# A change to a kernel

A Trainium2 kernel in Tile for eight cores. Each change is traced through the code before it is run; then its result is given, and at the end why.

## The inputs

From the reference program:

~~~python
D_MODEL = 1024
BATCH = 1
SEQ = 512
DEPTH = 2
GRID_W = 64
CTX_LEN = 256
N_MIXERS = 2
N_RET_LAYERS = (DEPTH + 1) // 2
N_CONV_LAYERS = DEPTH // 2
RET_HEADS = 4
RET_QK_DIM = D_MODEL // RET_HEADS
RET_V_DIM = 2 * RET_QK_DIM
RET_QK_TOTAL = RET_HEADS * RET_QK_DIM
RET_V_TOTAL = RET_HEADS * RET_V_DIM
RET_IN_DIM = 2 * RET_QK_TOTAL + 2 * RET_V_TOTAL
RET_CHUNK = 128
ROPE_AXES = (64, 96, 96)
ROPE_THETA = 10000.0
CONV_WIDTH = 31
N_EXPERTS = 64
TOP_K = 8
N_GROUPS = 8
TOPK_GROUPS = 4
EXPERT_DIM = 256
SHARED_DIM = 256
ROUTE_SCALE = 2.5
MOE_BLOCK = 128
NORM_EPS = 1e-6
LN_EPS = 1e-5
kernel_name = 'hybrid_retention_conformer_moe_dit'
_drawn_inputs = setup_float32
def setup_float32(seed: int = 0) -> dict:
    key = jax.random.key(0)
    ks = jax.random.split(key, 32)
    def nrm(k, shape, scale):
        return jax.random.normal(k, shape, jnp.float32) * scale
    D = D_MODEL
    p = 1.0 - 2.0 ** (-5.0 - np.arange(RET_HEADS))
    decay_base = jnp.asarray(np.log(p / (1.0 - p)), jnp.float32)
    return {
        'x': nrm(ks[0], (BATCH, SEQ, D), 1.0),
        'c': nrm(ks[1], (BATCH, D), 1.0),
        'ctx': nrm(ks[2], (BATCH, CTX_LEN, D), 1.0),
        'c_ctx': nrm(ks[3], (D,), 1.0),
        'mod_w': nrm(ks[4], (DEPTH, D, 6 * D), 0.5 * D ** -0.5),
        'mod_b': nrm(ks[5], (DEPTH, 6 * D), 0.02),
        'norms': 1.0 + nrm(ks[6], (DEPTH, 4, D), 0.05),
        'ret_w_in': nrm(ks[7], (N_RET_LAYERS, D, RET_IN_DIM), D ** -0.5),
        'ret_w_out': nrm(ks[8], (N_RET_LAYERS, RET_V_TOTAL, D), RET_V_TOTAL ** -0.5),
        'ret_decay': decay_base[None, None, :] + nrm(ks[9], (N_RET_LAYERS, 2, RET_HEADS), 0.1),
        'conv_w1': nrm(ks[10], (N_CONV_LAYERS, D, 2 * D), D ** -0.5),
        'conv_b1': nrm(ks[11], (N_CONV_LAYERS, 2 * D), 0.02),
        'conv_dw': nrm(ks[12], (N_CONV_LAYERS, CONV_WIDTH, D), CONV_WIDTH ** -0.5),
        'conv_b_dw': nrm(ks[13], (N_CONV_LAYERS, D), 0.02),
        'conv_ln_g': 1.0 + nrm(ks[14], (N_CONV_LAYERS, D), 0.05),
        'conv_ln_b': nrm(ks[15], (N_CONV_LAYERS, D), 0.02),
        'conv_w2': nrm(ks[16], (N_CONV_LAYERS, D, D), D ** -0.5),
        'conv_b2': nrm(ks[17], (N_CONV_LAYERS, D), 0.02),
        'moe_router': nrm(ks[18], (DEPTH, D, N_EXPERTS), D ** -0.5),
        'moe_bias': nrm(ks[19], (DEPTH, N_EXPERTS), 0.01),
        'moe_w1': nrm(ks[20], (DEPTH, N_EXPERTS, D, EXPERT_DIM), D ** -0.5),
        'moe_w3': nrm(ks[21], (DEPTH, N_EXPERTS, D, EXPERT_DIM), D ** -0.5),
        'moe_w2': nrm(ks[22], (DEPTH, N_EXPERTS, EXPERT_DIM, D), EXPERT_DIM ** -0.5),
        'shared_w1': nrm(ks[23], (DEPTH, D, SHARED_DIM), D ** -0.5),
        'shared_w3': nrm(ks[24], (DEPTH, D, SHARED_DIM), D ** -0.5),
        'shared_w2': nrm(ks[25], (DEPTH, SHARED_DIM, D), SHARED_DIM ** -0.5),
    }
def setup_float32(seed=0):
    import zlib
    import numpy as np
    out = dict(_drawn_inputs(seed))
    spreads = {}
    factors = {'conv_b1': 3.302, 'conv_ln_b': 3.652, 'conv_b2': 2.819}
    for name, (base, spread) in spreads.items():
        noise = np.random.default_rng([zlib.crc32(name.encode()), seed]).standard_normal(out[name].shape)
        drawn = base * np.exp(spread * noise) if base else spread * noise
        out[name] = __import__('jax').numpy.asarray(drawn.astype(out[name].dtype))
    for name, factor in factors.items():
        out[name] = (out[name] * factor).astype(out[name].dtype)
    return out
def setup_inputs():
    return {k: jnp.asarray(v).astype(jnp.bfloat16) for k, v in setup_float32(0).items()}
~~~

## The kernel

This version passes the check below. Parts that the changes do not touch are left out, as marked.

~~~python
import contextlib
import numpy as np
import concourse.bass as bass
import concourse.tile as tile
from concourse import mybir
BF = mybir.dt.bfloat16
F16 = mybir.dt.float16
F32 = mybir.dt.float32
I32 = mybir.dt.int32
U32 = mybir.dt.uint32
ALU = mybir.AluOpType
ACT = mybir.ActivationFunctionType
AX = mybir.AxisListType
RG = [list(range(8))]
EIGHT = ("core_a", "core_b", "hbm")
# ... lines 16 to 21 stand in the diff
        "ctx": (None, EIGHT, None),
        "c": (None, EIGHT),
        "c_ctx": (EIGHT,),
        "mod_w": (None, EIGHT, None),
        "ret_decay": (None, None, ("core_a", "core_b")),
        "ret_w_out": (None, EIGHT, None),
        "conv_dw": (None, None, EIGHT),
        "conv_b_dw": (None, EIGHT),
    }
def _rope_table():
    theta, axes, grid_w, t, l = 10000.0, (64, 96, 96), 64, 512, 256
    tok = np.arange(t)
    pos_lat = np.stack([np.full(t, l), tok // grid_w, tok % grid_w], -1).astype(np.float32)
    pos_ctx = np.stack([np.arange(l), np.zeros(l), np.zeros(l)], -1).astype(np.float32)
    pos = np.concatenate([pos_lat, pos_ctx], 0)
    parts = []
    for a, d in enumerate(axes):
        inv = np.float32(theta) ** (-np.arange(0, d, 2, dtype=np.float32) / np.float32(d))
        parts.append(pos[:, a : a + 1] * inv[None, :].astype(np.float32))
    ang = np.concatenate(parts, -1).astype(np.float32)
    return np.stack([np.cos(ang).T, np.sin(ang).T], 1).astype(np.float16)
def bc(ap, axis, n):
    t = ap.unsqueeze(axis)
    shape = list(t.shape)
    shape[axis] = n
    return t.to_broadcast(shape)
def kernel(tc, ins, outs):
    nc = tc.nc
    V, S, G, T, SY = nc.vector, nc.scalar, nc.gpsimd, nc.tensor, nc.sync
    out = outs[0]
    ins = {k: v[tuple(slice(None) for _ in v.shape)] for k, v in ins.items()}
    t_rope = nc.inline_tensor(np.ascontiguousarray(_rope_table()), name="rope_tab")
    t_pid = nc.inline_tensor(np.stack([np.arange(8), 8 * np.arange(8)], 1).astype(np.float32), name="pid_tab")
    t_tri = nc.inline_tensor((np.arange(64)[:, None] < np.arange(64)[None, :]).astype(np.float16), name="tri_tab")
    pair = (np.arange(8)[:, None] // 2 == np.arange(8)[None, :] // 2).astype(np.float32)
    t_hd = nc.inline_tensor(np.ascontiguousarray(pair[:, ::2]), name="head_tab")
    EN = mybir.EngineType
    st = contextlib.ExitStack()
    with st:
        st.enter_context(tc.manual_schedule(engines={EN.SP, EN.PE, EN.Pool, EN.Activation}))
        cst = st.enter_context(tc.tile_pool(name="cst", bufs=1))
# ... lines 63 to 66 left out
        psB = st.enter_context(tc.tile_pool(name="psB", bufs=3, space=bass.MemoryType.PSUM))
        dram = st.enter_context(tc.tile_pool(name="dram", bufs=2, space=bass.MemoryType.DRAM))
        def pa(shape=(128, 512), dt=F32):
            return psA.tile(list(shape), dt, tag="a", name="pa")
        def pb(shape=(128, 512), dt=F32):
            return psB.tile(list(shape), dt, tag="b", name="pb")
        def tt(o, a, b, op, eng=None):
            (eng or V).tensor_tensor(o, a, b, op)
        def exchange(*groups, behind=None):
            outs_ = [o for g in groups for o, _, _, _ in g]
            with tc.collective(replica_groups=RG, shared_outs=outs_, sems=len(groups)) as cc:
                incs = []
                for sem, g in zip(cc.sems, groups):
                    incs.append(
# ... lines 81 to 84 left out
                for sem, g, inc in zip(cc.sems, groups, incs):
                    cc.wait_inc(sem, inc, acquire=[o for o, _, _, _ in g])
# ... lines 87 to 96 left out
        def load(o, i):
# ... lines 98 to 103 left out
            paced.append(d)
        def free(o, i, eng=None):
            (eng or SY).dma_start(out=o, in_=i)
        def warm(n):
            ps = pa()
            for _ in range(n):
                T.matmul(ps[:], idh[:], zt[:, 0:512], start=True, stop=True)
        def table(name):
            S.preload_act_table_set(name)
        SILU, LNEXP = "silu_and_others", "natural_log_exp_and_others"
# ... lines 114 to 116 left out
        ep = early.enter_context(tc.tile_pool(name="early", bufs=1))
        table(LNEXP)
# ... lines 119 to 122 left out
        S.dma_start(out=cs[:, 0:1], in_=ins["c"].rearrange("a p -> p a"))
        S.dma_start(out=cs[:, 1:2], in_=ins["c_ctx"].unsqueeze(1))
# ... lines 125 to 127 left out
        G.memset(idf[:], 1.0)
        G.affine_select(idf[:], idf[:], [[1, 128]], ALU.is_equal, 0.0, base=0, channel_multiplier=-1)
        pid = SY.partition_id()
        pidg = G.partition_id()
# ... lines 132 to 148 left out
        S.dma_start(out=htab[:], in_=t_hd[:])
        trit = cst.tile([64, 64], F16, name="trit")
        S.dma_start(out=trit[:], in_=t_tri[:])
        def expert_parts(l, e, w, pid=pid):
            w1 = w[:, 0:2048].rearrange("p (k f) -> p k f", k=8)
            w3 = w[:, 2048:4096].rearrange("p (k f) -> p k f", k=8)
            w2 = w[:, 4096:6144].rearrange("p (c d) -> p c d", c=2)
            parts = []
            for t, nm, n in ((w1, "moe_w1", 8), (w3, "moe_w3", 8), (w2, "moe_w2", 2)):
                v = ins[nm][l].rearrange("e (k p) f -> e p k f", p=128)[bass.ds(pid * 8 + e, 1)]
                parts.append((t, v.rearrange("a p k f -> p (a k) f")))
# ... lines 160 to 165 left out
        def load_indirect(idx, w, which=(0, 1, 2)):
            for i in which:
                nm, k = (("moe_w1", 8), ("moe_w3", 8), ("moe_w2", 2))[i]
                G.indirect_dma_start(
                    w[:, i * 2048 : (i + 1) * 2048], None,
                    ins[nm].rearrange("l e (p k) f -> (l e p) (k f)", k=k),
# ... lines 172 to 192 left out
        G.memset(zt[:], 0.0)
# ... lines 194 to 203 left out
        eps6 = cst.tile([128, 1], F32, name="eps6")
        V.memset(eps6[:], 1e-6)
# ... lines 206 to 208 left out
        idh = cst.tile([128, 128], F16, name="idh")
        id_op = V.tensor_copy(idh[:], idf[:])
# ... lines 211 to 214 left out
        iota0 = cst.tile([128, 1], F32, name="iota0")
        onec = cst.tile([64, 1], F16, name="onec")
        V.memset(onec[:], 1.0)
        ones128 = cst.tile([128, 512], F16, name="ones128")
        V.memset(ones128[:], 1.0)
        ones64 = ones128[0:64, :]
        TW, CW = 896, 640
        Tt = ep.tile([128, TW], F32, name="Tt", tag="Tt")
        Ct = ep.tile([128, CW], F32, name="Ct")
        r0 = Tt
        r1 = ep.tile([128, TW], F32, name="r1")
        c0 = Ct
        c1 = ep.tile([128, CW], F32, name="c1")
        G.iota(r0[:], [[1, TW]], base=-384, channel_multiplier=-1, allow_small_or_imprecise_dtypes=True)
        G.iota(c0[:], [[1, CW]], base=128, channel_multiplier=-1, allow_small_or_imprecise_dtypes=True)
        iota1 = cst.tile([128, 1], F32, name="iota1")
        G.iota(iota1[:], [[0, 1]], base=1, channel_multiplier=1, allow_small_or_imprecise_dtypes=True)
        G.iota(iota0[:], [[0, 1]], base=0, channel_multiplier=1, allow_small_or_imprecise_dtypes=True)
        ejm = cst.tile([64, 8], F32, name="ejm")
        G.iota(ejm[:], [[-1, 8]], base=0, channel_multiplier=1, allow_small_or_imprecise_dtypes=True)
        e128 = cst.tile([64, 1], F32, name="e128")
        G.iota(e128[:], [[0, 1]], base=0, channel_multiplier=128, allow_small_or_imprecise_dtypes=True)
        sq = ep.tile([96, 1024], BF, name="sq", tag="xn")
        ssx = ep.tile([96, 1], F32, name="ssx")
        ssy = ep.tile([96, 1], F32, name="ssy")
        S.activation(sq[:, 576:1024], xt[:, 576:1024], ACT.Square, scale=1.0 / 32, accum_out=ssy[:])
# ... lines 241 to 267 stand in the diff
        mr1 = cst.tile([128, 8, 32], F32, name="mr1")
        xall = [ep.tile([128, 8, 4, 96], F16, name="xall%d" % i, tag="late%d" % i) for i in range(2)]
        exchange(
            [(mr1[:], ms1[:], "repeat", "R p f -> S p R f"), (xall[0][:], xnT[:, 0:4], "repeat", "R p k t -> S p R k t")],
            [(xall[1][:], xnT[:, 4:8], "repeat", "R p k t -> S p R k t")],
        )
        after(xnT[0:1, 7, 0:2])
        SY.dma_start(out=rope[:], in_=t_rope[:])
        SY.dma_start(out=wq, in_=win[:, :, bass.ds(hoff, 256)])
        SY.dma_start(out=wv[:], in_=win[:, :, bass.ds(pid * 256 + 2048, 256)])
        SY.dma_start(out=wg[:], in_=win[:, :, bass.ds(pid * 256 + 4096, 256)])
        after(xall[0][0:1, 0, 0, 0:2])
# ... lines 280 to 294 left out
        mtp = pa([128, 160], BF)
# ... lines 296 to 301 left out
        tp2 = pa([128, 8, 64], BF)
# ... lines 303 to 306 left out
        lg = cst.tile([128, 2], F32, name="lg")
        ab = cst.tile([128, 2], F32, name="ab")
        decf = cst.tile([128, 2], F32, name="decf")
        dec_op = V.tensor_copy(decf[:], dec[:])
        order(dec_op, xT_op)
        V.tensor_scalar(ab[:], decf[:], -1.0, None, ALU.mult)
        tt(ab[:], ab[:], decf[:], ALU.max)
        S.activation(ab[:], ab[:], ACT.Exp, scale=-1.0)
        S.activation(ab[:], ab[:], ACT.Ln, bias=1.0)
        V.tensor_scalar(lg[:], decf[:], 0.0, None, ALU.min)
        tt(lg[:], lg[:], ab[:], ALU.subtract)
        r1_op = V.tensor_scalar(r1[:], r0[:], -1.0, 0.0, ALU.mult, ALU.max)
        order(r1_op, xT_op)
# ... lines 320 to 332 stand in the diff
        A0 = cst.tile([128, 8, 2], F32, name="A0")
        V.scalar_tensor_tensor(A0[:], m0[:, 1, :, :], 1.0, bc(norm[:, 0, 0, :], 2, 2), ALU.add, ALU.mult)
# ... lines 335 to 347 stand in the diff
        kO = ep.tile([128, 768], F16, name="kO")
        qE = ep.tile([128, 512], F16, name="qE")
        qO = ep.tile([128, 512], F16, name="qO")
        def rope_proj(w, src, n, off, oE, oO, scale):
            raw = []
            for hf in range(2):
                ps = pa([128, n])
                for k in range(8):
                    T.matmul(
                        ps[:], w[:, k, :].rearrange("p (q two) -> p two q", two=2)[:, hf, :], src[:, k, :],
# ... lines 358 to 360 left out
                S.activation(r[:], ps[:], ACT.Copy, scale=scale)
                raw.append(r)
            co = rope[:, 0, off : off + n]
            si = rope[:, 1, off : off + n]
            a = ep.tile([128, n], F16, name="ra", tag="ra", bufs=2)
            b = ep.tile([128, n], F16, name="rb", tag="rb", bufs=2)
            tt(a[:], raw[0][:], co, ALU.mult)
            tt(b[:], raw[1][:], si, ALU.mult)
            tt(oE, a[:], b[:], ALU.subtract)
            a2 = ep.tile([128, n], F16, name="ra2", tag="ra", bufs=2)
            b2_ = ep.tile([128, n], F16, name="rb2", tag="rb", bufs=2)
            tt(a2[:], raw[0][:], si, ALU.mult)
            tt(b2_[:], raw[1][:], co, ALU.mult)
            tt(oO, a2[:], b2_[:], ALU.add)
# ... lines 375 to 380 stand in the diff
        vt = ep.tile([128, 6, 256], F16, name="vt", tag="late0")
        for j in range(6):
            ps = pa([128, 256])
            for k in range(8):
                lhs = u[:, k, j * 128 : (j + 1) * 128] if j < 4 else uc[:, k, (j - 4) * 128 : (j - 3) * 128]
                T.matmul(ps[:], lhs, wv[:, k, :], start=(k == 0), stop=(k == 7))
            S.copy(vt[:, j, :], ps[:])
        pT = ep.tile([128, 6, 512], F16, name="pT", tag="late1")
        for j in range(6):
            ps = pa()
            T.matmul(ps[:], kE[:, j * 128 : (j + 1) * 128], qE[:], start=True, stop=False)
            T.matmul(ps[:], kO[:, j * 128 : (j + 1) * 128], qO[:], start=False, stop=True)
# ... lines 393 to 396 left out
            tt(pT[:, j, :], ps[:], m, ALU.mult)
        sg = ep.tile([128, 2, 512], F16, name="sg", tag="sg")
        for c in range(2):
            ps = pa()
            for k in range(8):
                T.matmul(ps[:], wg[:, k, c * 128 : (c + 1) * 128], u[:, k, :], start=(k == 0), stop=(k == 7))
            S.activation(sg[:, c, :], ps[:], ACT.Silu)
# ... lines 404 to 406 left out
        ss = pb([1, 512])
# ... lines 408 to 416 left out
        for c in range(2):
            ps = pb()
            for j in range(6):
                T.matmul(ps[:], vt[:, j, c * 128 : (c + 1) * 128], pT[:, j, :], start=(j == 0), stop=(j == 5))
            tt(
                gt[:, c, :].rearrange("p (j s t) -> p s j t", s=8, j=4), ps[:].rearrange("p (s j t) -> p s j t", s=8, j=4),
# ... lines 423 to 425 left out
            S.activation(sqo[:], ps[:], ACT.Square)
            sqs.append(sqo)
        ys = ep.tile([128, 2, 4, 512], F16, name="ys", tag="u")
        rvh = [wbig.tile([64, 8, 512], F16, name="rvh0", tag="C"), ep.tile([64, 8, 512], F16, name="rvh1", tag="wqk")]
        for f in range(2):
            op = [pa() for _ in range(4)]
# ... lines 432 to 436 left out
            if f == 0:
                S.copy(sss[:], ss[:])
            for j in range(4):
                (V.tensor_copy if j % 2 else S.copy)(ys[:, f, j, :], op[j][:])
        table(LNEXP)
        mp2 = pb([128, 48])
# ... lines 443 to 453 left out
        hps = pa([64, 4])
        T.matmul(hps[:], sr[:], htab[:], start=True, stop=True)
        hs = ep.tile([64, 4], F32, name="hs")
        S.activation(hs[:], hps[:], ACT.Ln, bias=eps6[0:64, :])
        S.activation(hs[:], hs[:], ACT.Exp, scale=-0.5)
        hd = ep.tile([64, 4, 64], F16, name="hd")
        gn_op = V.tensor_tensor(hd[:], bc(idh[0:64, 0:64], 1, 4), bc(hs[:], 2, 64), ALU.mult)
        warm(4)
        yps = pb([128, 8, 64])
# ... lines 463 to 480 left out
        wk2 = st.enter_context(tc.tile_pool(name="wk2", bufs=1, reuse_waits="tile"))
        mp = st.enter_context(tc.tile_pool(name="mp", bufs=1, reuse_waits="tile"))
        sh0 = mp.tile([128, 6144], BF, name="sh0", tag="sh0")
        shared0 = load_shared(0, sh0)
        consts = {}
        def moe_prep(l):
            wr, mb = routers[l]
            shb = wk2.tile([128, 8, 64], F32, name="shb", tag="shb")
            V.tensor_copy(shb[:], bc(md[:, l * 6 + 3, :], 2, 64))
            shh = wk2.tile([128, 8, 64], F16, name="shh", tag="shh")
            V.tensor_copy(shh[:], shb[:])
            wrf = cst.tile([128, 8, 64], F32, name="wrf%d" % l, tag="wrf")
            S.copy(wrf[:], wr[:])
            wra = cst.tile([128, 8, 64], F32, name="wra%d" % l, tag="wra")
            tt(wra[:], wrf[:], bc(vecs[:, l * 3 + 1, :], 2, 64), ALU.mult)
# ... lines 496 to 500 left out
        def moe_consts(l):
            shb, shh, wrf, _, _, cE, shr = consts[l]
            ce = pa([64, 64])
            for k in range(8):
                T.matmul(ce[:], shb[:, k, :], wrf[:, k, :], start=(k == 0), stop=(k == 7))
            for g in range(2):
                sp = pa()
                for k in range(4):
                    T.matmul(sp[0:64, k * 128 : (k + 1) * 128], shh[:, g * 4 + k, :], idh[:], start=True, stop=True)
                S.copy(shr[:, g * 512 : g * 512 + 512], sp[0:64, :])
            S.copy(cE[:], ce[:])
        def rms64(s, eps=1e-6):
            ps = pa([128, 64])
            for k in range(8):
                T.matmul(ps[:], onesD[:], s[:, k, :], start=(k == 0), stop=(k == 7))
            r = wk2.tile([128, 64], F32, name="rstd", tag="rstd", bufs=2)
            S.activation(r[:], ps[:], ACT.Ln, bias=(eps6 if eps < 5e-6 else eps5)[:])
            S.activation(r[:], r[:], ACT.Exp, scale=-0.5)
            return r
        def square(y):
            s = wk2.tile([128, 8, 64], BF, name="rsq", tag="rsq")
            S.activation(s[:], y, ACT.Square)
            return s
        def residual(y, hold, A, mid=None, wr=0):
            s = square(y)
            warm(2)
            ya = wk2.tile([128, 8, 64], F32, name="rya", tag="rya", bufs=2)
            tt(ya[:], y, bc(A, 2, 64), ALU.mult)
            r = rms64(s)
            hn = res.tile([128, 8, 64], F32, name="h", tag="h")
            tt(ya[:], ya[:], bc(r[:], 1, 8), ALU.mult)
# ... lines 532 to 536 left out
        def scaled(hh, A):
            ha = wk2.tile([128, 8, 64], F32, name="pha", tag="rya", bufs=2)
            tt(ha[:], hh[:], bc(A, 2, 64), ALU.mult)
            return ha
        def modulated(ha, r, sh, eng=None):
            t = wk2.tile([128, 8, 64], F32, name="mt", tag="mt")
            tt(t[:], ha[:], bc(r[:], 1, 8), ALU.mult, eng)
            ub = wk2.tile([128, 8, 64], F16, name="ub", tag="ub")
            tt(ub[:], t[:], bc(sh, 2, 64), ALU.add, eng)
            return ub
        def emit(hh):
            hb_ = wk2.tile([128, 8, 64], BF, name="hb_", tag="ub")
            V.tensor_copy(hb_[:, 0:4], hh[:, 0:4])
            V.tensor_copy(hb_[:, 4:8], hh[:, 4:8])
            ob = mp.tile([64, 1024], BF, name="ob", tag="sh0")
            oall = [mp.tile([64, 8, 512], BF, name="oall%d" % g, tag=("rvo", "big")[g]) for g in range(2)]
            of = out[0].rearrange("(r t) f -> t r f", r=8)
            for g in range(2):
                ps = pa([64, 4, 128], BF)
                for k in range(4):
                    T.transpose(ps[:, k, :], hb_[:, g * 4 + k, :], idb[:])
                (S.copy if g else V.tensor_copy)(ob[:, g * 512 : g * 512 + 512], ps[:].rearrange("t k p -> t (k p)"))
# ... lines 559 to 561 left out
        def finish(y, hold, A):
            s = square(y)
            warm(2)
            ya = wk2.tile([128, 8, 64], F32, name="rya", tag="rya", bufs=2)
            tt(ya[:], y, bc(A, 2, 64), ALU.mult)
            r = rms64(s)
            warm(6)
            hb_ = wk2.tile([128, 8, 64], BF, name="hb_", tag="ub")
            ob = mp.tile([64, 1024], BF, name="ob", tag="sh0")
            oa = [mp.tile([64, 2, 8, 256], BF, name="oall%d" % g, tag=("rvo", "big")[g]) for g in range(2)]
            oall = [oa[g // 2][:, g % 2] for g in range(4)]
            of = out[0].rearrange("(r t) f -> t r f", r=8)
            for g in range(4):
                k2, f2 = slice(2 * g, 2 * g + 2), slice(256 * g, 256 * g + 256)
                y_op = V.tensor_tensor(ya[:, k2], ya[:, k2], bc(r[:], 1, 2), ALU.mult)
# ... lines 577 to 579 left out
                ps = pa([64, 2, 128], BF)
                for k in range(2):
                    T.transpose(ps[:, k, :], hb_[:, g * 2 + k, :], idb[:])
                S.copy(ob[:, f2], ps[:].rearrange("t k p -> t (k p)"))
# ... lines 584 to 586 left out
        def debug(l_sh, A):
            ha = scaled(h, A)
            r = rms64(square(h[:]))
            t = wk2.tile([128, 8, 64], F32, name="mt", tag="mt")
            tt(t[:], ha[:], bc(r[:], 1, 8), ALU.mult)
            tt(t[:], t[:], bc(l_sh, 2, 64), ALU.add)
            emit(t)
        def r7():
            return mp.tile([128, 6144], BF, name="r7", tag="rvo")
        def x15():
            return mp.tile([128, 6144], BF, name="x15", tag="sh0")
        def wide(tag):
            return wbig.tile([128, 6144], BF, name="wide" + tag, tag=tag)
        moe_prep(0)
        h = residual(yps[:], h, vecs[:, 0, :], lambda: moe_consts(0))
        if STOP == "u0":
            return debug(md[:, 3, :], vecs[:, 1, :])
# ... lines 604 to 615 stand in the diff
            SY.dma_start(out=rows[0:31, :], in_=ins["conv_dw"][0])
            SY.dma_start(out=rows[31:39, :], in_=ins["conv_ln_g"][0].rearrange("(r p) -> r p", p=128))
            SY.dma_start(out=rows[39:47, :], in_=ins["conv_ln_b"][0].rearrange("(r p) -> r p", p=128))
            SY.dma_start(out=rows[47:55, :], in_=ins["conv_b2"][0].rearrange("(r p) -> r p", p=128))
            cb = cst.tile([128, 3], BF, name="cb")
            b1 = ins["conv_b1"][0].unsqueeze(1)
            SY.dma_start(out=cb[:, 0:1], in_=b1[bass.ds(pid * 128, 128), :])
            SY.dma_start(out=cb[:, 1:2], in_=b1[bass.ds(pid * 128 + 1024, 128), :])
            SY.dma_start(out=cb[:, 2:3], in_=ins["conv_b_dw"].rearrange("a p -> p a"))
            return rows, cb
# ... lines 626 to 634 left out
        def behind(e):
            if e < 6:
                if e == 4:
                    late["e0"] = expert_parts(1, 0, we(), pidg)
                return free(*late["e0"][1][e - 4], G)
            q = e - 2
            G.dma_start(out=mw[q], in_=ins["mod_w"][q // 3, :, (q % 3) * 2048 : (q % 3 + 1) * 2048])
        def load_cw1(w, cw1):
            c1_ = kp(ins["conv_w1"][0])
            for g in (1, 0):
                free(cw1[:, g], c1_[:, :, bass.ds(pidg * 128 + 1024 * g, 128)], G)
            free(w[:, 2:4], cw2_rows(0, 2), G)
        def load_cw2(wc):
# ... lines 648 to 650 left out
            _, e0 = expert_parts(1, 0, late["e0"][0])
            free(*e0[2])
            return w
        def prep1(rows, cb):
            rtp = pa([128, 56], BF)
# ... lines 656 to 661 left out
            diag = mp.tile([128, PT, 128], BF, name="diag", tag="sh0")
# ... lines 663 to 667 left out
        def moe(l, hh, shared, experts):
            _, _, _, wra, mb5, cE, shr = consts[l]
            acc = accs[l]
            s = square(hh[:])
            lgq = pa([64, 64])
            for k in range(8):
                T.matmul(lgq[:], hh[:, k, :], wra[:, k, :], start=(k == 0), stop=(k == 7))
            lgp = pa([64, 72])
            for k in range(8):
                T.matmul(lgp[:, 64:65], s[:, k, :], onesD[:, 0:1], start=(k == 0), stop=(k == 7))
            rt_ = wk2.tile([64, 1], F32, name="rt_", tag="rt_")
            S.activation(rt_[:], lgp[:, 64:65], ACT.Ln, bias=eps6[0:64, :])
            S.activation(rt_[:], rt_[:], ACT.Exp, scale=-0.5)
            ha = scaled(hh, vecs[:, l * 3 + 1, :])
            sc = wk2.tile([64, 64], F32, name="sc", tag="sc")
            V.scalar_tensor_tensor(sc[:], lgq[:], rt_[:, 0:1], cE[:], ALU.mult, ALU.add)
            S.activation(sc[:], sc[:], ACT.Exp, scale=-1.0)
            S.activation(sc[:], sc[:], ACT.Ln, bias=1.0)
            S.activation(sc[:], sc[:], ACT.Exp, scale=-1.0)
            ud = uds[l]
            uts, utbs = [], []
            for g in range(2):
                hp_ = pa()
                for k in range(4):
                    T.transpose(hp_[0:64, k * 128 : (k + 1) * 128], ha[:, g * 4 + k, :], idf[:])
                utb = wk2.tile([64, 512], F16, name="utb", tag="utb%d" % g)
                S.activation(utb[:], hp_[0:64, :], ACT.Copy, scale=rt_[:, 0:1])
                utbs.append(utb)
                uts.append(wk2.tile([64, 512], F16, name="ut", tag="ut%d" % g))
            tt(uts[0][:], utbs[0][:], shr[:, 0:512], ALU.add, G)
            r = rms64(s)
            table(SILU)
            warm(4)
            bi = wk2.tile([64, 8, 8], F32, name="bi", tag="bi")
            tt(bi[:].rearrange("p a b -> p (a b)"), sc[:], mb5[:], ALU.add)
            g8 = wk2.tile([64, 8, 8], F32, name="g8", tag="g8")
            for g in range(8):
                V.max(g8[:, g, :], bi[:, g, :])
            gs = wk2.tile([64, 8], F32, name="gs", tag="gs")
            tt(gs[:], g8[:, :, 0], g8[:, :, 1], ALU.add)
            gm = wk2.tile([64, 8], F32, name="gm", tag="gm")
            V.max(gm[:], gs[:])
            gp = wk2.tile([64, 8], F32, name="gp", tag="gp")
            V.tensor_scalar(gp[:], gs[:], gm[:, 3:4], 1.0, ALU.is_ge, ALU.subtract)
            mk = wk2.tile([64, 8, 8], F32, name="mk", tag="mk")
            V.scalar_tensor_tensor(mk[:], bc(gp[:], 2, 8), 1e30, bi[:], ALU.mult, ALU.add)
            m8 = wk2.tile([64, 8], F32, name="m8", tag="m8")
            V.max(m8[:], mk[:].rearrange("p a b -> p (a b)"))
            mkh = wk2.tile([64, 64], F16, name="mkh", tag="mkh")
            V.tensor_scalar(mkh[:], mk[:].rearrange("p a b -> p (a b)"), m8[:, 7:8], None, ALU.is_ge)
            wT = pa([64, 64], F16)
            T.transpose(wT[:], mkh[:], idh[0:64, 0:64])
            warm(11)
            wTs = wk2.tile([64, 64], F16, name="wTs", tag="wTs")
            V.tensor_copy(wTs[:], wT[:])
            ws = wk2.tile([64, 64], F32, name="ws", tag="ws")
            sm = wk2.tile([64, 1], F32, name="sm", tag="sm")
            V.scalar_tensor_tensor(ws[:], mk[:].rearrange("p a b -> p (a b)"), m8[:, 7:8], sc[:], ALU.is_ge, ALU.mult, accum_out=sm[:])
            V.reciprocal(sm[:], sm[:])
            wsh = wk2.tile([64, 64], F16, name="wsh", tag="wsh")
            V.tensor_scalar(wsh[:], ws[:], sm[:, 0:1], 2.5, ALU.mult, ALU.mult)
            sel = wk2.tile([64, 512], F16, name="sel", tag="sel")
            with tc.collective(replica_groups=RG, shared_outs=[ud[:], sel[:]], sems=3) as cc:
# ... lines 731 to 733 left out
                tt(uts[1][:], utbs[1][:], shr[:, 512:1024], ALU.add, G)
# ... lines 735 to 737 left out
                if l == 0:
                    zero_acc(0, (1,), lambda t, v: free(t, v, G))
                else:
                    free(*expert_parts(1, 4, experts[4], pidg)[1][2], G)
                cc.wait_inc(cc.sems[1], i1, acquire=[sel[:]])
                cc.wait_inc(cc.sems[0], i0, acquire=[ud[:]])
                cc.wait_inc(cc.sems[2], i2, acquire=[ud[:]])
            exps = dict(experts)
            after(sel[0:1, 0:2])
            exps[5], e5 = expert_parts(l, 5, x15() if l else wide("A"))
            e4 = expert_parts(l, 4, exps[4])[1]
            free(*(e4[1] if l else e5[0]))
            incl = wk2.tile([64, 512], F16, name="incl", tag="incl")
            V.tensor_tensor_scan(incl[:], ones64, sel[:], 0.0, ALU.mult, ALU.add)
            ub = modulated(ha, r, md[:, l * 6 + 3, :], G)
# ... lines 753 to 817 stand in the diff
            sm2 = wk2.tile([64, 4], F32, name="sm2", tag="sm2")
# ... lines 819 to 827 stand in the diff
                sp_ = pa([128, 2])
                T.matmul(sp_[0:64, 0:1], trit[:], b2h[:], start=True, stop=True)
                T.matmul(sp_[0:1, 1:2], b2h[:], onec[:], start=True, stop=True)
                V.tensor_copy(stc, sp_[0:64, 0:1])
                nov = wk2.tile([1, 1], I32, name="nov", tag="nov")
                V.tensor_copy(nov[:], sp_[0:1, 1:2])
                return nov
            def spare(j):
                d = blkt("spd", [64, 2], F32, 2)
                V.scalar_tensor_tensor(d[:, 0:1], pidc[:, 0:1], 8.0 * j, stc, ALU.add, ALU.subtract)
                tt(d[:, 1:2], d[:, 0:1], b2c, ALU.is_lt)
# ... lines 839 to 845 stand in the diff
                bp = pa([128, 66])
                T.matmul(bp[:, 0:2], ssel[:], rc[:], start=True, stop=True)
                T.matmul(bp[:, 2:66], ssel[:], idh[0:64, 0:64], start=True, stop=True)
                srow = mp.tile([128, 64], F16, name="srow", tag="srow%d" % (j > 0))
                V.tensor_copy(srow[:], bp[:, 2:66])
                io = blkt("io", [128, 1], F32, 2)
# ... lines 852 to 862 stand in the diff
            load(*e5[1])
            load(*e5[2])
            exps[6] = load_expert(l, 6, wide("B"), load)
            exps[7] = load_expert(l, 7, r7(), load)
            s1, s3, s2 = shared
            sp = pa([128, 4, 64])
            for i, wsh in enumerate((s1, s3)):
                for c in range(2):
                    for k in range(8):
                        T.matmul(sp[:, i * 2 + c, :], wsh[:, k, c * 128 : c * 128 + 128], ub[:, k, :], start=(k == 0), stop=(k == 7))
            ssil = wk2.tile([128, 2, 64], F32, name="ssil", tag="ssil")
            S.activation(ssil[:], sp[:, 0:2, :], ACT.Silu)
            shT = wk2.tile([128, 2, 64], F16, name="shT", tag="shT")
# ... lines 876 to 882 stand in the diff
                    T.matmul(yo[:, k, :], s2[:, c, k * 128 : (k + 1) * 128], shT[:, c, :], start=(k == 0 and c == 0), stop=False)
            hTs = []
            def second(e):
                y = gemm2(exps[e], hTs[e], slot_w(disp[e]))
                if e == 6 and l == 0:
                    late["l1"] = load_layer1a()
                scatter(y, disp[e][1])
# ... lines 890 to 907 stand in the diff
                    late["w"] = conv_bufs()
                if e in (2, 3, 4):
# ... lines 910 to 916 stand in the diff
                second(8)
# ... lines 918 to 924 stand in the diff
                            load_indirect(o[3], wov)
                            od = d_idx(*o[0:3])
                            ohT = gemm1(wov, xpose(od[0], True), True)
                            scatter(gemm2(wov, ohT, slot_w(od)), od[1])
                over[0] = False
                table(LNEXP)
                if l == 0:
                    late["prep"] = prep1(*late["l1"])
                inc = cc.remote_dma_broadcast_einops(
                    rv[:], acc[0:512, :], remote_sem=cc.sems[0], rearrange="R (S t) f -> S t R f"
# ... lines 935 to 942 left out
            for k in range(8):
                for r_ in range(8):
                    T.matmul(
                        yo[:, k, :], rv[:, r_, k * 128 : (k + 1) * 128], idh[0:64, 0:64],
# ... lines 947 to 952 left out
        wc, cw1 = late["w"]
        rt, cbf, diag = late["prep"]
        upad = mp.tile([128, 542], F16, name="upad")
        G.memset(upad[:, 0:15], 0.0)
        G.memset(upad[:, 527:542], 0.0)
# ... lines 958 to 960 left out
        ub = wk2.tile([128, 8, 64], F16, name="ub", tag="ub")
        for g in range(2):
            k4 = slice(4 * g, 4 * g + 4)
            t_op = V.tensor_tensor(ha[:, k4], ha[:, k4], bc(r[:], 1, 4), ALU.mult)
            if g:
                order(t_op, u_op)
            u_op = V.tensor_tensor(ub[:, k4], ha[:, k4], bc(md[:, 6, k4], 2, 64), ALU.add)
        ua = mp.tile([128, 2, 8, 4, 64], F16, name="ua", tag="rvo")
        cw2 = late["cw2"]
        experts1 = {0: late["e0"][0]}
        def behind_ua():
            routers.append(load_router(1, G))
            free(cw2[:, 4:6], cw2_rows(6, 8), G)
            experts1[1], e1 = expert_parts(1, 1, we(), pidg)
            free(*e1[0], G)
# ... lines 976 to 980 left out
        table(SILU)
        warm(9)
        za = pa()
        zg = pa()
# ... lines 985 to 994 left out
        cw2 = [wc[:, 2, :], wc[:, 3, :]] + [cw2[:, i, :] for i in range(6)]
        cf = mp.tile([128, 3, 512], F32, name="cf", tag="big")
        mp3 = pa([128, 32])
        mods(mp3, 48, 80, 48)
        ms3 = wk2.tile([128, 32], F32, name="ms3", tag="ms3")
        mr3 = wk2.tile([128, 8, 32], F32, name="mr3", tag="mr3")
        th = cf[:, 0, :]
        S.activation(th, zg[:], ACT.Tanh, scale=0.5, bias=cbf[:, 1:2])
# ... lines 1003 to 1014 left out
        cv = pa()
        for i in range(PT):
            T.matmul(cv[:], diag[:, i, :], upad[:, i : i + 512], start=(i == 0), stop=(i == PT - 1))
        table(LNEXP)
        cvs = mp.tile([128, 512], F16, name="cvs", tag="oh", bufs=2)
        tt(cvs[:], cv[:], dv, ALU.add)
        cr = mp.tile([128, 8, 64], F16, name="cr", tag="ug", bufs=2)
        sh1 = wide("A")
        shared1 = load_shared(1, sh1, None)
        exchange(
            [(cr[:], cvs[:], "rearrange", "R p (S t) -> S p R t")],
            behind=lambda: load_shared(1, sh1, lambda t, v: free(t, v, G)),
# ... lines 1027 to 1034 left out
        mup = pa([128, 64])
# ... lines 1036 to 1038 left out
        tt(dc, cr[:], bc(mup[:], 1, 8), ALU.subtract)
# ... lines 1040 to 1042 left out
        tt(dg, dc, bc(rt[:, 31:39], 2, 64), ALU.mult)
        r = rms64(s, 1e-5)
        table(SILU)
        warm(6)
        us = mp.tile([128, 8, 64], F16, name="us", tag="ug", bufs=2)
        yc = pa([128, 8, 64])
        for g in range(2):
            k4 = slice(4 * g, 4 * g + 4)
            g_op = V.tensor_tensor(dg[:, k4], dg[:, k4], bc(r[:], 1, 4), ALU.mult)
            if g:
                order(g_op, b_op)
            b_op = V.tensor_tensor(dg[:, k4], dg[:, k4], bc(rt[:, 39 + 4 * g : 43 + 4 * g], 2, 64), ALU.add)
            S.activation(us[:, k4], dg[:, k4], ACT.Silu)
# ... lines 1056 to 1061 left out
        table(LNEXP)
        ycs = cf[:, 0, :].rearrange("p (a b) -> p a b", a=8)
        tt(ycs, yc[:], bc(rt[:, 47:55], 2, 64), ALU.add)
# ... lines 1065 to 1068 left out
~~~

## The check

Each version is built for the chip and then run in the instruction-level simulator with its race detector on. The run must end, and the outputs must be finite and agree with the reference within bounds. A version can fail by a data race, a semaphore race, a deadlock, NaN or inf, wrong values, a read of memory that it has not written, or a refusal by the build. The simulator fills memory that was never written with NaN and refuses most reads of bytes that still belong to an earlier tile. Tile gives a tile its slot at its first write; tiles of one tag take their slots in the order in which the code first writes them, while other ready work may be reordered; a deadlock over slots is found when the kernel is built.

## Change 1, to the kernel above

~~~diff
--- before.py
+++ after.py
@@ -16,6 +16,7 @@
 D = 1024
 NTOK = 512
 STOP = None
+CAP = 112
 def input_shard_spec():
     return {
         "x": (None, EIGHT, None),
@@ -241,27 +242,27 @@
         sq_op = V.scalar_tensor_tensor(sq[:, 0:576], xt[:, 0:576], 1.0 / 1024, xt[:, 0:576], ALU.mult, ALU.mult, accum_out=ssx[:])
         order(sq_op, id_op)
         tt(ssx[:], ssx[:], ssy[:], ALU.add)
-        rx = ep.tile([96, 1], F32, name="rx")
-        S.activation(rx[:], ssx[:], ACT.Ln, bias=eps6[0:96, :])
-        S.activation(rx[:], rx[:], ACT.Exp, scale=-0.5)
         scv = cst.tile([128, 2], F16, name="scv")
         sce = cst.tile([128, 2], F32, name="sce")
         S.activation(sce[:], cs[:], ACT.Exp, scale=-1.0)
         S.activation(sce[:], sce[:], ACT.Ln, bias=1.0)
+        rx = ep.tile([96, 1], F32, name="rx")
+        S.activation(rx[:], ssx[:], ACT.Ln, bias=eps6[0:96, :])
+        S.activation(rx[:], rx[:], ACT.Exp, scale=-0.5)
         S.activation(sce[:], sce[:], ACT.Exp, scale=-1.0)
         scv_op = V.tensor_tensor(scv[:], sce[:], cs[:], ALU.mult)
         V.tensor_copy(idb[:], idf[:])
         xn = ep.tile([96, 1024], F16, name="xn", tag="xn")
         xn_op = V.tensor_scalar(xn[:], xt[:], rx[:, 0:1], None, ALU.mult)
+        tp = pa([128, 8, 96], F16)
+        for k in range(8):
+            T.transpose(tp[:, k, :], xn[:, k * 128 : (k + 1) * 128], idh[0:96, 0:96])
+        xnT = ep.tile([128, 8, 96], F16, name="xnT")
         mp1 = pa([128, 32])
         for j in range(16):
             T.matmul(mp1[:, 2 * j : 2 * j + 2], mw0[:, j * 128 : (j + 1) * 128], scv[:], start=True, stop=True)
         ms1 = cst.tile([128, 32], F32, name="ms1")
         S.copy(ms1[:], mp1[:])
-        tp = pa([128, 8, 96], F16)
-        for k in range(8):
-            T.transpose(tp[:, k, :], xn[:, k * 128 : (k + 1) * 128], idh[0:96, 0:96])
-        xnT = ep.tile([128, 8, 96], F16, name="xnT")
         order(scv_op, xn_op)
         xT_op = V.tensor_copy(xnT[:, 0:4], tp[:, 0:4])
         S.copy(xnT[:, 4:8], tp[:, 4:8])
@@ -320,13 +321,6 @@
         V.tensor_scalar(r0[:], r0[:], 0.0, None, ALU.max)
         c1_op = V.tensor_scalar(c1[:], c0[:], -1.0, 768.0, ALU.mult, ALU.add)
         order(c1_op, xT_op)
-        S.activation(c0[:], c0[:], ACT.Exp, scale=lg[:, 0:1])
-        S.activation(c1[:], c1[:], ACT.Exp, scale=lg[:, 1:2])
-        S.activation(r0[:], r0[:], ACT.Exp, scale=lg[:, 0:1])
-        S.activation(r1[:], r1[:], ACT.Exp, scale=lg[:, 1:2])
-        table(SILU)
-        G.affine_select(r0[:], r0[:], [[1, TW]], ALU.is_ge, 0.0, base=-384, channel_multiplier=-1)
-        G.affine_select(r1[:], r1[:], [[-1, TW]], ALU.is_ge, 0.0, base=384, channel_multiplier=1)
         m0 = cst.tile([128, 2, 8, 2], F32, name="m0")
         V.tensor_reduce(m0[:].rearrange("p a b c -> p (a b c)"), mr1[:].rearrange("p r f -> p f r"), AX.X, ALU.add)
         tt(m0[:], m0[:], bc(modb[:, 0:2, :], 3, 2), ALU.add)
@@ -335,13 +329,15 @@
         u = ep.tile([128, 8, 512], F16, name="u", tag="u")
         uc = ep.tile([128, 8, 256], F16, name="uc")
         for k in range(8):
-            xa = xall[k // 4]
-            u_last = V.tensor_scalar(
-                u[:, k, :].rearrange("p (r t) -> p r t", r=8), xa[:, :, k % 4, 0:64],
-                A0[:, k, 0:1], m0[:, 0, k, 0:1], ALU.mult, ALU.add,
-            )
+            uo = u[:, k, :].rearrange("p (r t) -> p r t", r=8)
+            xa = xall[k // 4][:, :, k % 4, 0:64]
+            if k in (2, 5, 7):
+                S.activation(uo, xa, ACT.Identity, scale=A0[:, k, 0:1], bias=m0[:, 0, k, 0:1])
+            else:
+                u_last = V.tensor_scalar(uo, xa, A0[:, k, 0:1], m0[:, 0, k, 0:1], ALU.mult, ALU.add)
+        for k in range(8):
             S.activation(
-                uc[:, k, :].rearrange("p (r t) -> p r t", r=8), xa[:, :, k % 4, 64:96],
+                uc[:, k, :].rearrange("p (r t) -> p r t", r=8), xall[k // 4][:, :, k % 4, 64:96],
                 ACT.Identity, scale=A0[:, k, 1:2], bias=m0[:, 0, k, 1:2],
             )
         kE = ep.tile([128, 768], F16, name="kE")
@@ -375,6 +371,13 @@
         warm(10)
         rope_proj(wk, u, 512, 0, kE[:, 0:512], kO[:, 0:512], 1.0)
         rope_proj(wq, u, 512, 0, qE[:], qO[:], 1.0 / 16)
+        S.activation(c0[:], c0[:], ACT.Exp, scale=lg[:, 0:1])
+        S.activation(c1[:], c1[:], ACT.Exp, scale=lg[:, 1:2])
+        S.activation(r0[:], r0[:], ACT.Exp, scale=lg[:, 0:1])
+        S.activation(r1[:], r1[:], ACT.Exp, scale=lg[:, 1:2])
+        table(SILU)
+        G.affine_select(r0[:], r0[:], [[1, TW]], ALU.is_ge, 0.0, base=-384, channel_multiplier=-1)
+        G.affine_select(r1[:], r1[:], [[-1, TW]], ALU.is_ge, 0.0, base=384, channel_multiplier=1)
         rope_proj(wk, uc, 256, 512, kE[:, 512:768], kO[:, 512:768], 1.0)
         tt(Ct[:], c0[:], c1[:], ALU.add, G)
         tt(Tt[:], r0[:], r1[:], ALU.add, G)
@@ -604,12 +607,12 @@
         ejs = cst.tile([64, 8], F32, name="ejs")
         ej_op = V.tensor_scalar(ejs[:], ejm[:], pidc[:, 1:2], None, ALU.is_equal)
         order(ej_op, u_last)
-        selp = cst.tile([64, 8, 128], F16, name="selp")
-        V.tensor_copy(selp[:], bc(ejs[:], 2, 128))
-        srp = pa([128, 8, 64])
+        selp = cst.tile([64, 8, CAP], F16, name="selp")
+        V.tensor_copy(selp[:], bc(ejs[:], 2, CAP))
+        srp = pa([CAP, 8, 64])
         for j in range(8):
             T.matmul(srp[:, j, :], selp[:, j, :], idh[0:64, 0:64], start=True, stop=True)
-        selr = cst.tile([128, 8, 64], F16, name="selr")
+        selr = cst.tile([CAP, 8, 64], F16, name="selr")
         V.tensor_copy(selr[:], srp[:])
         def load_layer1a():
             rows = cst.tile([55, 128], BF, name="rows")
@@ -753,65 +756,60 @@
             over = [False]
             def blkt(nm, shape, dt, bufs):
                 if over[0] and nm in ("ug", "y", "oh"):
-                    v = urs[:, ("ug", "y", "oh").index(nm) + 1, 0 : int(np.prod(shape[1:]))]
+                    v = over_rows[0 : shape[0], ("ug", "y", "oh").index(nm), 0 : int(np.prod(shape[1:]))]
                     return v.rearrange("p (k s) -> p k s", k=8) if nm == "ug" else v
                 if over[0]:
                     return mp.tile(shape, dt, name=nm + "o", tag=nm + "o")
                 return mp.tile(shape, dt, name=nm, tag=nm, bufs=bufs)
             def d_idx(sl, io, row):
-                ps = pa()
+                ps = pa((CAP, 512))
                 T.matmul(ps[:], sl, incl[:], start=True, stop=True)
-                tki = blkt("tki", [128, 1], F32, 4)
-                ix = blkt("ix", [128, 1], U32, 4)
-                oh = blkt("oh", [128, 512], F16, 2)
-                V.scalar_tensor_tensor(oh[:], ps[:], io, ones128[:], ALU.is_lt, ALU.mult, accum_out=ix[:])
+                tki = blkt("tki", [CAP, 1], F32, 4)
+                ix = blkt("ix", [CAP, 1], U32, 4)
+                oh = blkt("oh", [CAP, 512], F16, 2)
+                V.scalar_tensor_tensor(oh[:], ps[:], io, ones128[0:CAP, :], ALU.is_lt, ALU.mult, accum_out=ix[:])
                 ur = (urs[:, 0, :] if over[0] else urs[:, len(disp), :])
                 G.indirect_dma_start(ur[:], None, ud[:], bass.IndirectOffsetOnAxis(ap=ix[:, 0:1], axis=0))
-                V.scalar_tensor_tensor(tki[:], ix[:], 512.0, iota0[:], ALU.is_equal, ALU.mult)
-                six = blkt("six", [128, 1], U32, 9)
+                V.scalar_tensor_tensor(tki[:], ix[:], 512.0, iota0[0:CAP, :], ALU.is_equal, ALU.mult)
+                six = blkt("six", [CAP, 1], U32, 9)
                 tt(six[:], ix[:], tki[:], ALU.add)
                 return ur, six, row
             def slot_w(d):
-                wc = blkt("wc", [128, 1], F32, 3)
-                wtmp = blkt("wtmp", [128, 64], F16, 2)
+                wc = blkt("wc", [CAP, 1], F32, 3)
+                wtmp = blkt("wtmp", [CAP, 64], F16, 2)
                 V.scalar_tensor_tensor(wtmp[:], d[0][:, 1024:1088], 1.0, d[2], ALU.mult, ALU.mult, accum_out=wc[:])
                 return wc
-            def xpose(ur, dyn, two=False):
-                tp = pa([128, 8, 128], F16)
+            def xpose(ur, dyn):
+                tp = pa([128, 8, CAP], F16)
                 for k in range(8):
                     src = ur[:, 0:1024].rearrange("t (q k) -> t k q", k=8)[:, k, :] if dyn else ur[:, k * 128 : (k + 1) * 128]
-                    T.transpose(tp[:, k, :], src, idh[:])
-                ug = blkt("ug", [128, 8, 128], F16, 2)
-                if two:
-                    V.tensor_copy(ug[:, 0:4], tp[:, 0:4])
-                    S.copy(ug[:, 4:8], tp[:, 4:8])
-                else:
-                    S.copy(ug[:], tp[:])
+                    T.transpose(tp[:, k, :], src, idh[0:CAP, 0:CAP])
+                ug = blkt("ug", [128, 8, CAP], F16, 2)
+                V.tensor_copy(ug[:, 0:4], tp[:, 0:4])
+                S.copy(ug[:, 4:8], tp[:, 4:8])
                 return ug
             def gemm1(w, ug, dyn):
-                hp = pa([128, 4, 128])
-                for i in range(2):
-                    wi = w[:, i * 2048 : i * 2048 + 2048].rearrange("p (k f) -> p k f", k=8)
-                    for c in range(2):
+                sil = blkt("sil", [128, 2, CAP], F32, 2)
+                hT = blkt("hT", [128, 2, CAP], F16, 2)
+                for c in range(2):
+                    hp = pa([128, 2, CAP])
+                    for i in range(2):
+                        wi = w[:, i * 2048 : i * 2048 + 2048].rearrange("p (k f) -> p k f", k=8)
                         for k in range(8):
                             st_ = wi[:, k, :].rearrange("p (q c) -> p c q", c=2)[:, c, :] if dyn else wi[:, k, c * 128 : c * 128 + 128]
-                            T.matmul(hp[:, i * 2 + c, :], st_, ug[:, k, :], start=(k == 0), stop=(k == 7))
-                sil = blkt("sil", [128, 2, 128], F32, 2)
-                S.activation(sil[:], hp[:, 0:2, :], ACT.Silu)
-                hT = blkt("hT", [128, 2, 128], F16, 2)
-                tt(hT[:], sil[:], hp[:, 2:4, :], ALU.mult)
+                            T.matmul(hp[:, i, :], st_, ug[:, k, :], start=(k == 0), stop=(k == 7))
+                    S.activation(sil[:, c, :], hp[:, 0, :], ACT.Silu)
+                    tt(hT[:, c, :], sil[:, c, :], hp[:, 1, :], ALU.mult)
                 return hT
             def gemm2(w, hT, wc):
                 w2 = w[:, 4096:6144].rearrange("p (c d) -> p c d", c=2)
-                y = blkt("y", [128, 1024], F16, 4)
-                for f in range(2):
-                    yp = pa()
-                    for c in range(2):
-                        T.matmul(yp[:], hT[:, c, :], w2[:, c, f * 512 : (f + 1) * 512], start=(c == 0), stop=(c == 1))
-                    if f:
-                        V.tensor_scalar(y[:, 512:1024], yp[:], wc[:, 0:1], None, ALU.mult)
-                    else:
-                        S.activation(y[:, 0:512], yp[:], ACT.Copy, scale=wc[:, 0:1])
+                y = blkt("y", [CAP, 1024], F16, 4)
+                yp = [(pa if over[0] else pb)((CAP, 512)) for _ in range(2)]
+                for c in range(2):
+                    for f in range(2):
+                        T.matmul(yp[f][:], hT[:, c, :], w2[:, c, f * 512 : (f + 1) * 512], start=(c == 0), stop=(c == 1))
+                S.activation(y[:, 0:512], yp[0][:], ACT.Copy, scale=wc[:, 0:1])
+                V.tensor_scalar(y[:, 512:1024], yp[1][:], wc[:, 0:1], None, ALU.mult)
                 return y
             def scatter(y, six):
                 G.indirect_dma_start(acc[:], bass.IndirectOffsetOnAxis(ap=six[:, 0:1], axis=0), y[:], None, compute_op=ALU.add)
@@ -819,9 +817,9 @@
             b2c, stc = sm2[:, 0:1], sm2[:, 1:2]
             cnt = incl[:, 511:512]
             def count_spares():
-                t3 = wk2.tile([64, 3], F32, name="t3", tag="t3")
-                for i in range(3):
-                    V.tensor_scalar(t3[:, i : i + 1], cnt, 128.0 * (i + 1), None, ALU.is_gt)
+                t3 = wk2.tile([64, 4], F32, name="t3", tag="t3")
+                for i in range(4):
+                    V.tensor_scalar(t3[:, i : i + 1], cnt, float(CAP) * (i + 1), None, ALU.is_gt)
                 V.tensor_reduce(b2c, t3[:], AX.X, ALU.add)
                 b2h = wk2.tile([64, 1], F16, name="b2h", tag="b2h")
                 V.tensor_copy(b2h[:], b2c)
@@ -839,7 +837,7 @@
                 oh1 = blkt("oh1", [64, 1], F32, 2)
                 V.scalar_tensor_tensor(oh1[:], d[:, 0:1], 0.0, d[:, 1:2], ALU.is_ge, ALU.mult)
                 rc = blkt("rc", [64, 2], F16, 2)
-                V.tensor_scalar(rc[:, 0:1], d[:, 0:1], 1.0, 128.0, ALU.add, ALU.mult)
+                V.tensor_scalar(rc[:, 0:1], d[:, 0:1], 1.0, float(CAP), ALU.add, ALU.mult)
                 V.tensor_copy(rc[:, 1:2], e128[:])
                 ssel = mp.tile([64, 128], F16, name="ssel", tag="ssel%d" % (j > 0))
                 V.tensor_copy(ssel[:], oh1[:].to_broadcast([64, 128]))
@@ -852,11 +850,13 @@
                 tt(io[:], bp[:, 0:1], iota1[:], ALU.add)
                 wi = blkt("wi", [128, 1], U32, 2)
                 V.scalar_tensor_tensor(wi[:], bp[:, 1:2], l * 8192.0 - 1.0, iota1[:], ALU.add, ALU.add)
-                return ssel[:], io[:, 0:1], srow[:], wi[:, 0:1]
-            urs = mp.tile([128, 9, 1088], F16, name="urs", tag="big")
+                return ssel[:, 0:CAP], io[0:CAP, 0:1], srow[0:CAP, :], wi[:, 0:1]
+            urs_ = mp.tile([128, 9, 1088], F16, name="urs", tag="big")
+            urs = urs_[0:CAP]
+            over_rows = urs_[:, 1:4, :]
             disp = []
             for e in range(3):
-                disp.append(d_idx(selp[:, e, :], iota1[:, 0:1], selr[:, e, :]))
+                disp.append(d_idx(selp[:, e, :], iota1[0:CAP, 0:1], selr[0:CAP, e, :]))
             after(disp[0][0][0:1, 0:2])
             if l:
                 load(*e5[0])
@@ -876,7 +876,7 @@
             tt(shT[:], ssil[:], sp[:, 2:4, :], ALU.mult)
             nov = count_spares()
             warm(8)
-            ug = xpose(disp[0][0], False, True)
+            ug = xpose(disp[0][0], False)
             yo = pb([128, 8, 64])
             for k in range(8):
                 for c in range(2):
@@ -890,18 +890,15 @@
                 if l == 0 and 4 <= e < 8:
                     behind(e)
             for e in range(8):
-                if e >= 6:
-                    second(e - 1)
                 hTs.append(gemm1(exps[e], ug, False))
                 ug = xpose(disp[e + 1][0], e == 7)
                 for n in ((3, 4), (5,), (6,), (7,))[e] if e < 4 else ():
-                    disp.append(d_idx(selp[:, n, :], iota1[:, 0:1], selr[:, n, :]))
+                    disp.append(d_idx(selp[:, n, :], iota1[0:CAP, 0:1], selr[0:CAP, n, :]))
                 if e == 0:
                     spr = spare(0)
                 if e == 4:
                     disp.append(d_idx(*spr[0:3]))
-                if 0 < e < 6:
-                    second(e - 1)
+                second(e)
                 if e == 2:
                     spw = we()
                 if e == 3 and l == 0:
@@ -910,7 +907,6 @@
                     load_indirect(spr[3], spw, (e - 2,))
                 if e == 4:
                     exps[8] = spw
-            second(7)
             rv = mp.tile([64, 8, 1024], F16, name="rv", tag="rvo")
             with tc.collective(replica_groups=RG, shared_outs=[rv[:]], sems=1) as cc:
                 hTs.append(gemm1(exps[8], ug, True))
@@ -918,7 +914,7 @@
                 nv = nc.values_load(nov[0:1, 0:1], min_val=0, max_val=64)
                 over[0] = True
                 with tc.If(nv > 8):
-                    for j in range(1, 4):
+                    for j in range(1, 5):
                         with (tc.If(nv > 8 * j) if j > 1 else contextlib.nullcontext()):
                             o = spare(j)
                             wov = mp.tile([128, 6144], BF, name="wov", tag="sh0")
~~~

### Trace

1. The diff, hunk by hunk.
   - Constant: `CAP = 112`.
   - Prologue: the `rx` activations move between the `sce` ones; the `tp` transposes and `xnT` move ahead of `mp1`.
   - Decay: four Exp, `table(SILU)` and two `affine_select` move below the first two latent `rope_proj` calls.
   - Modulation: `u` chunks 2, 5, 7 go to ScalarE; the `uc` loop is separate.
   - Selectors: `selp`, `srp`, `selr` shrink to 112.
   - Dispatch blocks: `tki`, `ix`, `oh`, `six`, `wc`, `wtmp`, `ug`, `sil`, `hT`, `y` shrink; `gemm1` uses one `pa` bank per `c`; `gemm2` takes two `pb` banks (`pa` in overflow).
   - Spares: four thresholds, start `float(CAP)`, views cut to 112, `urs_`/`over_rows`.
   - Loop: `second(e)` runs in its own trip; overflow `range(1, 5)`.

2. Prologue. Could PE, held in program order, block? The transposes need `xn`, which needs `rx`; `rx` on ScalarE needs `ssx` and follows two `sce` steps needing only `cs`. `scv` follows `xn` by `order(scv_op, xn_op)`, and only then does PE need it for `mp1`. ScalarE runs `S.copy(ms1[:], mp1[:])` before `S.copy(xnT[:, 4:8], ...)`; neither feeds `mp1`. No cycle. `tp` is 8*96*2 = 1536 bytes, inside one bank.

3. Decay. Who writes `r0`, `r1`, `c0`, `c1`, `lg` before the moved Exp? The DVE ops ending in `c1_op` and the `lg` subtract, all still above. Who reads the decayed values in the gap? Between the old place and the new, the printed lines are modulation and `rope_proj`, using `rope`, `raw`, `u`, `w`; none names these tiles (358 to 360 are left out). The first consumers are `tt(Ct[:], c0[:], c1[:], ALU.add, G)` and its `Tt` partner, below both selects on the same Pool order. `table(SILU)` moves with them, so Exp still runs under the LNEXP set; the Trainium skill says copy and identity are filler in every set, which covers the activations before the switch.

4. Modulation. `u[:, k, :]` for k = 2, 5, 7 uses Identity with `A0[:, k, 0:1]` and `m0[:, 0, k, 0:1]`: the same scale-and-add, and per-partition fp32 operands are legal there. All eight chunks have a writer: V at 0, 1, 3, 4, 6, ScalarE at the rest. `u_last` is k = 6, so `order(ej_op, u_last)` has its name bound. All eight `uc` chunks are still written, with `xall[k // 4]` picking the right half.

5. Does a 112-row block lose tokens? An expert holds at most 512, so it needs at most five blocks: base plus four, matching thresholds 112, 224, 336, 448. A spare starts at `(d+1)*112`; base rows use `incl < p+1`. The first spare gives p+113, so coverage is contiguous. Total assignments are 512*8 = 4096 and each spare consumes at least 112 tokens beyond an earlier block: at most 36 spares. `spare(0)` covers indices 0 to 7 and j = 1..4 cover 8 to 39. Enough. Values in `rc[:, 0:1]` are multiples of 112, at most 40*112 = 4480 in size, exact in F16.

6. Absent slots: `ix` = 512, `six` = 512 + p with p up to 111, inside the former range of 128 dump rows. `ud` row 512 was already the gather target. Weight indices `wi` keep 128 rows because `io`, `bp` and `ssel` remain 128 wide and are cut only at return.

7. Shapes on PE. d_idx: stationary [64,112], moving `incl` [64,512], out `ps` [112,512]. xpose: source [112,128], identity `idh[0:CAP, 0:CAP]`, out [128,112]; the bank holds 8*224 = 1792 bytes. The skill says a 2-byte transpose writes pairs as words: runs of 112 are even and start at multiples of 224 bytes, so each element lands properly. gemm2: hT [128,112] against 512 columns gives [112,512], one bank.

8. Accumulation. In `gemm1`, `hp[:, 0]` and `hp[:, 1]` share a bank, and a start clears the bits of the whole bank. The i = 0 group finishes its k = 7 before i = 1 starts, so nothing accumulates after the clear. In `gemm2` the two interleaved groups (c outer, f inner) would hurt in one bank, but `yp` is a list of two tiles, hence two banks.

9. psB has `bufs=3`. `yo` holds one across the loop (its stop comes after the exchange); `yp` takes two. Trip 0: three in use. Trip 1: gemm2 waits for ScalarE's `y[:, 0:512]` and DVE's `y[:, 512:1024]` from trip 0, both independent of later PE work, with `wc` computed from `disp`. Trip 7 and `second(8)` repeat this. Overflow uses `pa`. Earlier `pb` users (`yps`, `mp2`) have their printed reads before this. No slot cycle.

10. Loop order. Trip 0: gemm1(0), xpose(1), d_idx(3), d_idx(4), spare, second(0). Trip 4: `disp[8]` gather, second(4), `behind(4)`, then `load_indirect(..., (2,))`. Trip 7: xpose(8) reads `disp[8]`, issued in trip 4. `we()` is called for `spw` at trip 2 and for `late["e0"]` at trip 4, with `conv_bufs` at trip 3 between: the order is the old one. Any expert slot `late["e0"]` reuses among 0 to 4 has its gemm2 already issued. The `we` and `conv_bufs` bodies are left out. `rv` in tag "rvo" follows `second(7)`, so expert 7's readers precede it.

11. Overflow rows. `over_rows` is `urs_[:, 1:4, :]`: `ug` on 128 partitions of row 1, 8*112 = 896 of 1088 columns; `y` in row 2, `oh` in row 3, 112 partitions each. Are partitions 112 to 127 read unwritten? The base gathers never fill them, but `ug` is written on all 128 by the two copies from `tp` before gemm1 reads it. `ur` uses row 0, a different row. The call `xpose(od[0], True)` fits the new two-argument signature, as do the other two.

12. The V and ScalarE copies in `xpose` both read bank `tp`. An unordered pair would be a collision, but same-bank accesses of two engines inside one tensor are serialized by the scheduler. `yp[0]` and `yp[1]` are separate banks.

13. Weighing. No certain fault was found. The riskiest new access is the pair of `pb` tiles per `gemm2` beside a live `yo`; `yp = [(pa if over[0] else pb)((CAP, 512)) for _ in range(2)]` fits three slots exactly and both evacuations directly follow. Residual doubt lies in unseen buffer helpers. A pass is forecast.

Verdict before the run: it passes the check (chance of passing: 84 in 100).

### Result

The version passed the check.

## Why change 1 passed

A near version deadlocked:

~~~text
concourse.bass_interp.DeadlockException: Deadlock detected!
Tile pb_1961 (needed by I-1866, BassTileConditionalBlock from kernel.py::916) is waiting for a slot of tag 'b' of pool 'psB' (bufs=3); only 1 of that tag's slots is held (by pb_1124), but this control-flow block can't start until as many are free as its body uses.
If the tiles on a line above must be live at the same time, raise bufs= for their tag or give some of them another tag.
Core 0, ins I-2290, InstLoadActFuncSet from kernel.py::113 deadlocked waiting for instruction I-1866, BassTileConditionalBlock from kernel.py::916 to start in instruction I-2290
[cut]
~~~

From that version to this one:

~~~diff
--- before.py
+++ after.py
@@ -805,5 +805,5 @@
                 w2 = w[:, 4096:6144].rearrange("p (c d) -> p c d", c=2)
                 y = blkt("y", [CAP, 1024], F16, 4)
-                yp = [pb((CAP, 512)) for _ in range(2)]
+                yp = [(pa if over[0] else pb)((CAP, 512)) for _ in range(2)]
                 for c in range(2):
                     for f in range(2):
~~~

The easiest place to break is the overflow block `with tc.If(nv > 8):`. While it runs, `yo = pb([128, 8, 64])` is still live. The shared expert's matmuls enter it with `stop=False`, and the matmuls that add `rv` to it stand after the block.

The near version wrote `yp = [pb((CAP, 512)) for _ in range(2)]` everywhere. Each of the four passes `j` in `range(1, 5)` then takes two `pb` tiles, eight requests in all. The deciding rule comes from the message: the block "can't start until as many are free as its body uses". One of the three slots was held by `pb_1124`; `yo` is the only printed tag-`b` tile live across the block. That leaves two. The block did not start on two, so its body needs more than two. `yo` could be freed only after the block, so the table load behind it waited for ever.

`(pa if over[0] else pb)` closes this. `over[0] = True` is set before the block, so inside it `yp` takes tag `a`, and no printed `pa` tile is live across it. Outside the block, two `yp` tiles beside `yo` fit three slots. The kernel before the change took `pa()` in every `gemm2`, which protected it.

On a chip. No chip run of this version is shown, and a pass in the simulator leaves that open.

The trace in hindsight. The forecast was right. Steps 9 and 13 decided it: step 9 counts `yo` plus two `yp` tiles against `bufs=3` and notes "Overflow uses `pa`", and step 13 quotes the exact line. Neither states why that choice is needed: the block starts only when its body's slots are free, with `yo` held across it. Step 13 credits instead the loop fit and the evacuations.

Step 9 is false in "Earlier `pb` users (`yps`, `mp2`) have their printed reads before this": no read of `mp2` is printed; it falls among left-out lines.

Step 3 is false in naming only DVE ops as the writers: the only printed writer of `c0` before the moved Exp is the Pool's `G.iota(c0[:], ...)`, which also stands above. Step 5 gives a false reason for its bound: a spare may hold a single token, and the 112 tokens counted for it are those of the full block before it; the bound of 36 still holds.

Step 10 covers the slot of `late["e0"]` only if it belonged to one of experts 0 to 4. The pass settles step 13's doubt about unseen helpers in the simulator only.

To carry over. When matmul output tiles used inside a `tc.If` body move to another PSUM tag, check which slots of that tag are held by tiles read only after the block. The block needs its body's slots free before it starts, even where the same tiles fit in straight-line code.
